# A change to a kernel

A Trainium2 kernel in raw Bass. Each change is traced through the code before it is run; then its result is given, and at the end why.

## The inputs

From the reference program:

~~~python
D_MODEL = 1024
BATCH = 1
SEQ = 512
DEPTH = 1
N_HEADS = 8
HEAD_DIM = 64
ATTN_WIDTH = N_HEADS * HEAD_DIM
MOBA_BLOCK = 256
MOBA_TOPK = 3
Q_CHUNK = 32
SGU_CHUNK = 128
SGU_GROUPS = 8
SGU_WIDTH = D_MODEL // 2
SGU_GROUP_DIM = SGU_WIDTH // SGU_GROUPS
N_BRANCHES = 2
IN_WIDTH = 3 * ATTN_WIDTH + 2 * SGU_WIDTH + N_BRANCHES * D_MODEL
N_EXPERTS = 32
EXPERT_TOPK = 4
D_EXPERT = D_MODEL
SWIGLU_LIMIT = 7.0
SWIGLU_ALPHA = 1.702
ROW_BLOCK = 128
NORM_EPS = 1e-5
kernel_name = "hybrid_moba_gmlp_moe_layer"
_drawn_inputs = setup_inputs
def setup_inputs(seed: int = 0) -> dict:
    key = jax.random.key(seed)
    ks = jax.random.split(key, 20)
    f32 = jnp.float32
    nrm = lambda k, shape, fan_in: jax.random.normal(k, shape, f32) * (fan_in ** -0.5)
    L = DEPTH
    return {
        "x": jax.random.normal(ks[0], (BATCH, SEQ, D_MODEL), f32),
        "mix_norm_g": 1.0 + 0.05 * jax.random.normal(ks[1], (L, D_MODEL), f32),
        "w_in": nrm(ks[2], (L, D_MODEL, IN_WIDTH), D_MODEL),
        "w_attn_out": nrm(ks[3], (L, ATTN_WIDTH, D_MODEL), ATTN_WIDTH),
        "sgu_ln_g": 1.0 + 0.05 * jax.random.normal(ks[4], (L, SGU_WIDTH), f32),
        "sgu_ln_b": 0.01 * jax.random.normal(ks[5], (L, SGU_WIDTH), f32),
        "w_spatial": nrm(ks[6], (L, SGU_GROUPS, SGU_CHUNK, SGU_CHUNK), SGU_CHUNK),
        "b_spatial": 1.0 + 0.01 * jax.random.normal(ks[7], (L, SGU_GROUPS, SGU_CHUNK), f32),
        "w_sgu_out": nrm(ks[8], (L, SGU_WIDTH, D_MODEL), SGU_WIDTH),
        "w_mix_out": nrm(ks[9], (L, D_MODEL, D_MODEL), D_MODEL),
        "ffn_norm_g": 1.0 + 0.05 * jax.random.normal(ks[10], (L, D_MODEL), f32),
        "w_router": nrm(ks[11], (L, D_MODEL, N_EXPERTS), D_MODEL),
        "b_router": 0.01 * jax.random.normal(ks[12], (L, N_EXPERTS), f32),
        "w_gate_up": nrm(ks[13], (L, N_EXPERTS, D_MODEL, 2 * D_EXPERT), D_MODEL),
        "b_gate_up": 0.01 * jax.random.normal(ks[14], (L, N_EXPERTS, 2 * D_EXPERT), f32),
        "w_down": nrm(ks[15], (L, N_EXPERTS, D_EXPERT, D_MODEL), D_EXPERT),
        "b_down": 0.01 * jax.random.normal(ks[16], (L, N_EXPERTS, D_MODEL), f32),
        "final_norm_g": 1.0 + 0.05 * jax.random.normal(ks[17], (D_MODEL,), f32),
    }
def setup_inputs(seed=0):
    import zlib
    import numpy as np
    out = dict(_drawn_inputs(seed))
    spreads = {}
    factors = {'sgu_ln_b': 3.551, 'b_spatial': 3.743, 'b_gate_up': 8.0, 'b_down': 8.0}
    for name, (base, spread) in spreads.items():
        noise = np.random.default_rng([zlib.crc32(name.encode()), seed]).standard_normal(out[name].shape)
        drawn = base * np.exp(spread * noise) if base else spread * noise
        out[name] = jnp.asarray(drawn.astype(out[name].dtype))
    for name, factor in factors.items():
        out[name] = (out[name] * factor).astype(out[name].dtype)
    return out
~~~

## The kernel

This version passes the check below. Parts that the changes do not touch are left out, as marked.

~~~python
from contextlib import ExitStack
import concourse.bass as bass
from concourse import mybir
F32 = mybir.dt.float32
F32R = mybir.dt.float32r
BF16 = mybir.dt.bfloat16
I32 = mybir.dt.int32
U32 = mybir.dt.uint32
ALU = mybir.AluOpType
ACT = mybir.ActivationFunctionType
AX_X = mybir.AxisListType.X
P = 128
D = 1024
KD = D // P
SEQ = 512
TT = SEQ // P
HEADS, HD = 8, 64
ATTN_W = HEADS * HD
SGU_W = D // 2
GROUPS = 8
E = 32
TOPK = 4
EPS = 1e-5
LIMIT, ALPHA = 7.0, 1.702
FAR = -1.0e30
SKIP = 65536.0
PIECE = 2048
N_IN = (3 * ATTN_W + 2 * SGU_W + 2 * D) // 256
N_MIX = N_IN + 2 + 2 + D // 256
RAW_A, SPLIT_A = 3, 2
RAW_B, SPLIT_B = 6, 4
EARLY = RAW_B + 2
PER_E = 12
GU_P = 8
MAX_OVER = (SEQ * TOPK) // (P + 1)
BLOCKS = 48
IDENT, DIST, ROUTE_CONSTS, LATE_CONSTS = 2, 4, 11, 18
CONSTS = 16 * (3 + GROUPS + 1)
assert E + MAX_OVER < BLOCKS and PER_E % RAW_B == 0 and PER_E % SPLIT_B == 0
def build(nc, x, mix_norm_g, w_in, w_attn_out, sgu_ln_g, sgu_ln_b, w_spatial, b_spatial, w_sgu_out, w_mix_out,
          ffn_norm_g, w_router, b_router, w_gate_up, b_gate_up, w_down, b_down, final_norm_g, out):
    ctx = ExitStack()
    with ctx:
        base = -(-nc.sbuf_base // 64) * 64
        count = [0]
        def at(offset, shape, dt, name):
            count[0] += 1
            return nc.alloc_sbuf_tensor_at(name, shape, dt, offset=base + offset)
        K = 1024
        raw = [at(8 * K * s, [P, PIECE], F32, f"raw{s}") for s in range(RAW_A)]
        whi = [at(24 * K + 8 * K * s, [P, PIECE], F32R, f"whi{s}") for s in range(SPLIT_A)]
        wlo = [at(40 * K + 8 * K * s, [P, PIECE], F32R, f"wlo{s}") for s in range(SPLIT_A)]
        h2 = at(56 * K, [P, TT, D], F32, "h2")
        qT = at(56 * K, [P, HEADS // 2, SEQ], F32, "qT")
        kT = at(64 * K, [P, HEADS // 2, SEQ], F32, "kT")
        S0 = 72 * K
        small_at = [S0]
        def small(shape, dt, name):
            n = 1
            for v in shape[1:]:
                n *= v
            size = -(-n * (2 if dt == BF16 else 4) // 64) * 64
            t = at(small_at[0], shape, dt, name)
            small_at[0] += size
            return t
        ident = small([P, P], F32, "ident")
        gcol = small([P, KD], F32, "gcol")
        fcol = small([P, KD], F32, "fcol")
        stat = small([P, 4, 8], F32, "stat")
        bn = small([P, TT, 6], F32, "bn")
        mv = small([P, TT, 2], F32, "mv")
        negmax = small([P, 2, 4], F32, "negmax")
        rowsum = small([P, 2, 4], F32, "rowsum")
        rinv = small([P, 2, 4], F32, "rinv")
        top8 = small([P, TT, 8], F32, "top8")
        idx8 = small([P, TT, 8], U32, "idx8")
        topw = small([P, TT, TOPK], F32, "topw")
        wsum = small([P, TT], F32, "wsum")
        xidx = small([P, BLOCKS], I32, "xidx")
        yidx = small([P, BLOCKS], I32, "yidx")
        expert_of = small([P, BLOCKS], I32, "expert_of")
        n_blocks = small([P, 1], I32, "n_blocks")
        cur_x = small([P, 1], I32, "cur_x")
        cur_y = small([P, 1], I32, "cur_y")
        late = small([P, 16], F32, "late")
        wlate = small([P, TT], F32, "wlate")
        xlast = small([P, 1], F32, "xlast")
        brow = small([P, E], F32, "brow")
        assert small_at[0] <= 76 * K, small_at[0]
        A0 = 76 * K
        xnh = at(A0, [P, KD, SEQ], F32R, "xnh")
        xnl = at(A0 + 16 * K, [P, KD, SEQ], F32R, "xnl")
        gates = at(A0 + 32 * K, [P, 2 * KD, SEQ], F32, "gates")
        x_in = at(A0 + 32 * K, [P, TT, D], F32, "x_in")
        xn = at(A0 + 48 * K, [P, TT, D], F32, "xn")
        v = at(A0 + 64 * K, [P, TT, ATTN_W], F32, "v")
        sgh = at(A0 + 64 * K, [P, 4, SEQ], F32R, "sgh")
        prob = at(A0 + 72 * K, [P, 1280], F32, "prob")
        probT = at(A0 + 77 * K, [P, 1280], F32, "probT")
        sgl = at(A0 + 72 * K, [P, 4, SEQ], F32R, "sgl")
        u = at(A0 + 82 * K, [P, 4, SEQ], F32, "u")
        vv = at(A0 + 90 * K, [P, TT, SGU_W], F32, "vv")
        wsp = at(A0 + 90 * K, [P, GROUPS, P], F32, "wsp")
        ah = at(A0 + 98 * K, [P, HEADS // 2, SEQ], F32R, "ah")
        al = at(A0 + 106 * K, [P, HEADS // 2, SEQ], F32R, "al")
        wspT = at(A0 + 114 * K, [P, GROUPS, P], F32, "wspT")
        dist = at(A0 + 118 * K, [P, SEQ], F32, "dist")
        lng = at(A0 + 120 * K, [P, SGU_W], F32, "lng")
        lnb = at(A0 + 122 * K, [P, SGU_W], F32, "lnb")
        bsp = at(A0 + 124 * K, [P, 4, P], F32, "bsp")
        assert 76 + 126 <= 207
        R0 = A0 + 64 * K
        hn = at(R0, [P, TT, D], F32, "hn")
        hT = at(R0 + 16 * K, [P, KD, SEQ], F32, "hT")
        wr = at(R0 + 32 * K, [P, KD, E], F32, "wr")
        frow = at(A0 + 60 * K, [P, D], F32, "frow")
        rt_at = [0]
        def region(offset):
            rt_at[0] = offset
        def rt(shape, dt, name):
            n = 1
            for w in shape[1:]:
                n *= w
            t = at(rt_at[0], shape, dt, name)
            rt_at[0] += -(-n * (2 if dt == BF16 else 4) // 64) * 64
            return t
        region(R0 + 33 * K)
        iota_e = rt([P, 48], F32, "iota_e")
        iota_s = rt([P, P], F32, "iota_s")
        pcol = rt([P, 1], F32, "pcol")
        kcol = rt([P, 16], F32, "kcol")
        before = rt([P, P], BF16, "before")
# ... lines 133 to 151 left out
        hot_v = rt([P, 16, 96], BF16, "hot_v")
        row = rt([P, 48], F32, "row")
        rnk = rt([P, 48], F32, "rnk")
        skp = rt([P, 48], F32, "skp")
        exf = rt([P, 16], F32, "exf")
# ... lines 157 to 164 left out
        seld = at(A0 + 56 * K + 512, [2 * E, P], F32R, "seld")
        selt = at(A0 + 57 * K, [2 * E, BLOCKS], F32, "selt")
        xgat = at(A0 + 60 * K, [P, D], F32, "xgat")
        B0 = A0 + 64 * K
# ... lines 169 to 183 left out
        ps = ctx.enter_context(nc.psum_tensor("ps", [P, 8, 512], F32))
        hn_dram = nc.dram_tensor("hn_dram", (SEQ, D), F32).ap()
        y_dram = nc.dram_tensor("y_dram", (SEQ * TOPK, D), F32).ap()
        def sem(name):
            return ctx.enter_context(nc.semaphore(name))
# ... lines 189 to 197 left out
        pool_made = sem("pool_made")
        dve_step = sem("dve_step")
# ... lines 200 to 216 left out
        xidx_ready, tables_ready = sem("xidx_ready"), sem("tables_ready")
        exps_in, exps_out = sem("exps_in"), sem("exps_out")
        bias_made = sem("bias_made")
        idx_copied, idx_seen, x_landed, y_stored = sem("idx_copied"), sem("idx_seen"), sem("x_landed"), sem("y_stored")
        selh_made, seld_made = sem("selh_made"), sem("seld_made")
        x_turned, xth_made, xtl_made = sem("x_turned"), sem("xth_made"), sem("xtl_made")
        gu_done, gate_made, up_made, sig_made, gu_mult, hid_made = (
            sem("gu_done"), sem("gate_made"), sem("up_made"), sem("sig_made"), sem("gu_mult"), sem("hid_made"))
# ... lines 225 to 240 left out
        def piece_source(n):
            if n < N_IN:
                return win[n], 8
            if n < N_IN + 2:
                return wao[n - N_IN], 4
            if n < N_IN + 4:
                return wso[n - N_IN - 2], 4
            return wmo[n - N_IN - 4], 8
        def mix_slot(n):
            k = piece_source(n)[1]
            return (whi[n % SPLIT_A][:].rearrange("p (k c) -> p k c", k=k),
                    wlo[n % SPLIT_A][:].rearrange("p (k c) -> p k c", k=k))
# ... lines 253 to 257 left out
        def y_load(i):
            return 2 * (i // 4) + i % 2, i // 2 % 2
        def y_slot(i):
            return (i + 4) % RAW_B
        def wait_task(eng, task):
            if ends_piece[task]:
                eng.wait_ge(piece_used, task_piece[task] + 1)
            else:
                eng.wait_ge(task_done, sum(not x for x in ends_piece[:task + 1]))
# ... lines 267 to 275 left out
        def _(sp):
            def expert_source(e, j):
                if j < GU_P:
                    return w_gate_up[0][e, j * P:(j + 1) * P, :]
                return w_down[0][e, (j - GU_P) * 256:(j - GU_P + 1) * 256, :].rearrange("(p two) c -> p (two c)", two=2)
# ... lines 281 to 314 left out
            def load(turn, j, expert):
                sp.wait_ge(low_made, (turn - 1) * PER_E + (M0 + GU_P + j - RAW_B + 1))
                sp.dma_start(raw_b[j % RAW_B][:], expert_source(expert, j % PER_E)).then_inc(raw_landed[j % RAW_B], 16)
# ... lines 318 to 329 left out
            for i in range(4):
                sp.wait_ge(low_made, nb * PER_E + (M0 + GU_P + i - PER_E - RAW_B + 1))
                sp.dma_start(raw_b[i][:], expert_source(last, GU_P + i)).then_inc(raw_landed[i], 16)
            sp.wait_ge(y_stored, nb * 16)
            for i in range(2 * TT):
                t, half = y_load(i)
# ... lines 336 to 345 left out
            sp.wait_ge(out_stored, 16 * TT)
        @block.gpsimd
        def _(pool):
            made = [0]
            def step(ins, wait=True):
                made[0] += 1
                ins.then_inc(pool_made, 1)
                if wait:
                    pool.wait_ge(pool_made, made[0])
            step(nc.gpsimd.memset(ident[:], 0.0))
            step(nc.gpsimd.affine_select(out=ident[:], in_=ident[:], compare_op=ALU.not_equal, fill=1.0, base=0,
                                         pattern=[[-1, P]], channel_multiplier=1))
            step(nc.gpsimd.iota(dist[:], pattern=[[1, SEQ]], base=-(SEQ - P), channel_multiplier=-1,
                                allow_small_or_imprecise_dtypes=True))
            step(nc.gpsimd.affine_select(out=dist[:], in_=dist[:], compare_op=ALU.is_ge, fill=FAR, base=SEQ - P,
                                         pattern=[[-1, SEQ]], channel_multiplier=1))
            pool.wait_ge(wspT_made, 2)
            nc.gpsimd.affine_select(out=wspT[:], in_=wspT[:], compare_op=ALU.is_ge, fill=0.0, base=0,
                                    pattern=[[0, GROUPS], [1, P]], channel_multiplier=-1).then_inc(wsp_masked, 1)
            pool.wait_ge(piece_used, N_IN + 4)
            pool.dma_start(wr[:], w_router[0].rearrange("(k p) e -> p k e", p=P)).then_inc(wr_loaded, 16)
            for half in range(2):
                pool.dma_start(biasr[half * E:(half + 1) * E, 0:2 * D], b_gate_up[0]).then_inc(bias_loaded, 16)
                pool.dma_start(biasr[half * E:(half + 1) * E, 2 * D:3 * D], b_down[0]).then_inc(bias_loaded, 16)
            step(nc.gpsimd.iota(iota_e[:], pattern=[[1, 48]], base=0, channel_multiplier=0,
                                allow_small_or_imprecise_dtypes=True))
            step(nc.gpsimd.iota(iota_s[:], pattern=[[1, P]], base=0, channel_multiplier=0,
                                allow_small_or_imprecise_dtypes=True))
            step(nc.gpsimd.iota(pcol[:], pattern=[[1, 1]], base=0, channel_multiplier=1,
                                allow_small_or_imprecise_dtypes=True))
            step(nc.gpsimd.iota(kcol[:], pattern=[[1, TT], [TT, TOPK]], base=1, channel_multiplier=0,
                                allow_small_or_imprecise_dtypes=True))
            step(nc.gpsimd.memset(onesb[:], 1.0))
            step(nc.gpsimd.memset(ones_e[:], 1.0))
            step(nc.gpsimd.affine_select(out=before[:], in_=onesb[:], compare_op=ALU.is_gt, fill=0.0, base=0,
                                         pattern=[[1, P]], channel_multiplier=-1))
            pool.wait_ge(ml_made, KD)
            pool.dma_start(frow[:], ffn_norm_g[0].rearrange("(o c) -> o c", o=1).broadcast_to((P, D))).then_inc(frow_loaded, 16)
            step(nc.gpsimd.memset(selt[:], 0.0))
            step(nc.gpsimd.affine_select(out=selt[:], in_=selt[:], compare_op=ALU.not_equal, fill=1.0, base=0,
                                         pattern=[[-1, BLOCKS]], channel_multiplier=1))
            step(nc.gpsimd.affine_select(out=selt[:], in_=selt[:], compare_op=ALU.not_equal, fill=1.0, base=-E,
                                         pattern=[[-1, BLOCKS]], channel_multiplier=1))
            last_token = nc.gpsimd.to_reg(SEQ - 1)
            last_row = nc.gpsimd.to_reg(SEQ * TOPK - 1)
            def gather(b, copies):
                nc.gpsimd.tensor_copy(cur_x[:], xidx[:, bass.ds(b, 1)]).then_inc(idx_copied, 1)
                pool.wait_ge(idx_copied, copies)
                pool.sem_inc(idx_seen, 1)
                pool.indirect_dma_start(out=xgat[:], out_offset=None, in_=hn_dram,
                                        in_offset=bass.IndirectOffsetOnAxis(ap=cur_x[:, 0:1].bitcast(U32), axis=0),
                                        bounds_check=last_token, oob_is_err=False).then_inc(x_landed, 16)
            def scatter(b, copies):
                nc.gpsimd.tensor_copy(cur_y[:], yidx[:, bass.ds(b, 1)]).then_inc(idx_copied, 1)
                pool.wait_ge(idx_copied, copies)
                pool.sem_inc(idx_seen, 1)
                pool.indirect_dma_start(out=y_dram, out_offset=bass.IndirectOffsetOnAxis(ap=cur_y[:, 0:1].bitcast(U32), axis=0),
                                        in_=yb[:], in_offset=None,
                                        bounds_check=last_row, oob_is_err=False).then_inc(y_stored, 16)
            def select(dst, e, signal):
                nc.gpsimd.tensor_copy(dst[:], selt[:, bass.ds(e, 1)].broadcast_to((2 * E, P))).then_inc(signal, 1)
            select(selh, 0, selh_made)
            select(seld, 0, seld_made)
            for t in range(TT):
                pool.wait_ge(hn_made, t + 1)
                pool.dma_start(hn_d[t], hn[:, t, :]).then_inc(hn_stored, 16)
            step(nc.gpsimd.memset(xgat[:], 0.0))
            pool.wait_ge(low_made, M0 + 1)
            for m in (1, 2):
                pool.wait_ge(high_made, M0 + m + 1)
                nc.gpsimd.tensor_tensor(wlo_b[m][:], raw_b[m][:], whi_b[m][:].bitcast(F32), ALU.subtract).then_inc(low_made, 1)
            pool.wait_ge(xidx_ready, 1)
            pool.wait_ge(hn_stored, 16 * TT)
            gather(0, 1)
            pool.wait_ge(x_turned, 1)
            gather(1, 2)
            pool.wait_ge(tables_ready, 1)
            nb = pool.value_load(n_blocks[0:1, 0:1], min_val=E, max_val=E + MAX_OVER)
            step(nc.gpsimd.memset(yb[:], 0.0))
            scatter(nb - 1, 3)
            pool.wait_ge(gu_done, 1)
            select(selh, 1, selh_made)
            pool.dma_start(gfin[:], final_norm_g.rearrange("(o c) -> o c", o=1).broadcast_to((P, D))).then_inc(bias_loaded, 16)
            nc.gpsimd.tensor_copy(xlast[:], xidx[:, bass.ds(nb - 1, 1)]).then_inc(pool_made, 1)
            nc.gpsimd.iota(iota_t[:], pattern=[[1, SEQ]], base=0, channel_multiplier=0,
                           allow_small_or_imprecise_dtypes=True).then_inc(pool_made, 1)
            with pool.Fori(1, nb) as e:
                now = pool.value_load(expert_of[0:1, bass.ds(e, 1)], min_val=0, max_val=E - 1)
                after = pool.value_load(expert_of[0:1, bass.ds(e + 1, 1)], min_val=0, max_val=E - 1)
                pool.wait_ge(x_turned, e + 1)
                pool.wait_ge(x_landed, e * 16 + 16)
                gather(e + 1, e * 2 + 2)
                pool.wait_ge(gu_done, e + 1)
                select(selh, after, selh_made)
                pool.wait_ge(y_made, e)
                scatter(e - 1, e * 2 + 3)
                select(seld, now, seld_made)
                pool.wait_ge(y_stored, e * 16 + 16)
            pool.wait_ge(x_landed, nb * 16 + 16)
        @block.scalar
        def _(act):
            def mix_high(n):
                act.wait_ge(raw_landed[n % RAW_A], 16 * (n // RAW_A + 1))
                if n >= SPLIT_A:
                    act.wait_ge(piece_used, n - SPLIT_A + 1)
                nc.scalar.activation(whi[n % SPLIT_A][:], raw[n % RAW_A][:], ACT.Copy).then_inc(high_made, 1)
            for t in range(TT + 1):
                if t < TT:
                    act.wait_ge(x_loaded[t], 16)
                    nc.scalar.activation(xn[:, t, :], x_in[:, t, :], ACT.Square, accum_out=stat[:, t, 0:1]).then_inc(sum_made, 1)
                if t >= 1:
                    act.wait_ge(mean_made, t)
                    nc.scalar.activation(stat[:, t - 1, 2:3], stat[:, t - 1, 1:2], ACT.Sqrt).then_inc(root_made, 1)
            act.wait_ge(gcol_loaded, 16)
            mix_high(0)
            for k in range(KD):
                act.wait_ge(xT_turned, k + 1)
                nc.scalar.activation(xnh[:, k, :], ps[:, k, :], ACT.Copy, scale=gcol[:, k:k + 1]).then_inc(xnh_made, 1)
            mix_high(1)
            def spatial_weights():
                for c in range(2):
                    act.wait_ge(wsp_turned, c + 1)
                    nc.scalar.activation(wspT[:, 4 * c:4 * c + 4, :], ps[:, 4 + c, :].rearrange("p (g t) -> p g t", g=4),
                                         ACT.Copy).then_inc(wspT_made, 1)
            def evac(task):
                wait_task(act, task)
                n, c = task // 2, task % 2
                src = ps[:, task % 4, :]
                if n < 2:
                    nc.scalar.activation(qT[:, task, :], src, ACT.Copy, scale=HD ** -0.5).then_inc(act_evac, 1)
                elif n < 4:
                    nc.scalar.activation(kT[:, task - 4, :], src, ACT.Copy).then_inc(act_evac, 1)
                elif n < 6:
                    nc.scalar.activation(v[:, 2 * c:2 * c + 2, (n - 4) * 256:(n - 3) * 256],
                                         src.rearrange("p (t d) -> p t d", t=2), ACT.Copy).then_inc(act_evac, 1)
                elif n < 8:
                    nc.scalar.activation(u[:, task - 12, :], src, ACT.Gelu).then_inc(act_evac, 1)
                elif n < 10:
                    nc.scalar.activation(vv[:, 2 * c:2 * c + 2, (n - 8) * 256:(n - 7) * 256],
                                         src.rearrange("p (t d) -> p t d", t=2), ACT.Gelu).then_inc(act_evac, 1)
                else:
                    nc.scalar.activation(gates[:, task - 20, :], src, ACT.Copy).then_inc(act_evac, 1)
            for n in range(N_IN):
                if n >= 1:
                    mix_high(n + 1)
                if n == 1:
                    spatial_weights()
                evac(2 * n)
                ht, hs = n - 10, n - 9
                if ht >= 0:
                    act.wait_ge(prob_turned, ht + 1)
# ... lines 497 to 525 left out
                act.wait_ge(merged, d + 1)
                nc.scalar.activation(xnh[:, d, :], gates[:, d, :], ACT.Copy).then_inc(mh_made, 1)
            mix_high(N_IN + 5)
            mix_high(N_IN + 6)
            act.wait_ge(bias_loaded, 16 * 4)
            nc.scalar.activation(bias[:], biasr[:], ACT.Copy).then_inc(bias_made, 1)
            mix_high(N_IN + 7)
            def high(j, s_raw, turns, free):
                act.wait_ge(raw_landed[s_raw], turns)
                act.wait_ge(piece_used, free)
                nc.scalar.activation(whi_b[j][:], raw_b[s_raw][:], ACT.Copy).then_inc(high_made, 1)
            mix_turns = [16 * len([i for i in range(N_MIX) if i % RAW_A == s]) if s < RAW_A else 0 for s in range(EARLY)]
            def first_high(m):
                high(m % SPLIT_B, m, mix_turns[m] + 16,
                     max(M0 - 2 + m + 1 if m < 2 else M0, M0 + m - SPLIT_B + 1))
            def square(t):
                nc.scalar.activation(hn[:, t, :], h2[:, t, :], ACT.Square, accum_out=stat[:, t, 0:1]).then_inc(h2_sum, 1)
            def turned(half):
                for b in range(4):
                    act.wait_ge(h2_turned, 4 * half + b + 1)
                    nc.scalar.activation(hT[:, 2 * b:2 * b + 2, half * 256:(half + 1) * 256],
                                         ps[:, 4 - 4 * half + b, :].rearrange("p (k s) -> p k s", k=2),
                                         ACT.Copy).then_inc(hT_made, 1)
            act.wait_ge(dve_evac, H2_DONE - 1)
            square(0)
            square(1)
            turned(0)
            first_high(0)
            act.wait_ge(dve_evac, H2_DONE)
            square(2)
            square(3)
            turned(1)
            act.wait_ge(h2_sum, 2 * TT)
            nc.scalar.activation(stat[:, :, 2:3], stat[:, :, 1:2], ACT.Sqrt).then_inc(h2_root, 1)
            act.wait_ge(rinv_made, 1)
            for t in range(TT):
                act.wait_ge(hg_made, t + 1)
                nc.scalar.activation(hn[:, t, :], hn[:, t, :], ACT.Copy, scale=stat[:, t, 3:4]).then_inc(hn_made, 1)
            first_high(1)
            first_high(2)
            first_high(3)
            act.wait_ge(exps_in, 1)
            nc.scalar.activation(topw[:], topw[:], ACT.Exp).then_inc(exps_out, 1)
            def tokens_high(e):
                act.wait_ge(x_turned, e + 1)
                nc.scalar.activation(xth[:], t_ps.rearrange("p (k s) -> p k s", k=KD), ACT.Copy).then_inc(xth_made, 1)
            def hidden_high(e):
                act.wait_ge(hid_turned, e + 1)
                nc.scalar.activation(hth[:], t_ps.rearrange("p (k s) -> p k s", k=KD), ACT.Copy).then_inc(hth_made, 1)
            def sigmoid(e):
                act.wait_ge(gate_made, e + 1)
                nc.scalar.activation(sg[:], gm[:], ACT.Sigmoid, scale=ALPHA).then_inc(sig_made, 1)
            def rows(e):
                act.wait_ge(y_done, e + 1)
                nc.scalar.activation(yb[:], y_ps, ACT.Copy).then_inc(y_made, 1)
            tokens_high(0)
            for m in range(4, GU_P):
                first_high(m)
            def loop_high(e, j):
                s_raw = j % RAW_B
                turns = mix_turns[s_raw] + 16 * (j // RAW_B + 2)
                act.wait_ge(raw_landed[s_raw], (e - 1) * (16 * PER_E // RAW_B) + turns)
                act.wait_ge(piece_used, (e - 1) * PER_E + (M0 + GU_P + j - SPLIT_B + 1))
                nc.scalar.activation(whi_b[(GU_P + j) % SPLIT_B][:], raw_b[s_raw][:], ACT.Copy).then_inc(high_made, 1)
            loop_high(1, 0)
            loop_high(1, 1)
            tokens_high(1)
            sigmoid(0)
            act.wait_ge(tables_ready, 1)
            nb = act.value_load(n_blocks[0:1, 0:1], min_val=E, max_val=E + MAX_OVER)
            act.wait_ge(y_stored, 16)
            with act.Fori(1, nb) as e:
                for j in range(PER_E):
                    loop_high(e, j + 2)
                    if j == 4:
                        hidden_high(e - 1)
                    if j == 8:
                        tokens_high(e + 1)
                    if j == 10:
                        sigmoid(e)
                rows(e - 1)
            loop_high(nb, 2)
            hidden_high(nb - 1)
            loop_high(nb, 3)
            act.wait_ge(y_done, nb)
            nc.scalar.activation(yh[:], y_ps, ACT.Copy).then_inc(yh_made, 1)
            for t in range(TT):
                act.wait_ge(late_added, t + 1)
                nc.scalar.activation(gm[:], h2[:, t, :], ACT.Square, accum_out=stat[:, t, 0:1]).then_inc(fin_sum, 1)
                act.wait_ge(fin_sum, 2 * t + 2)
                nc.scalar.activation(stat[:, t, 2:3], stat[:, t, 1:2], ACT.Sqrt).then_inc(fin_root, 1)
        @block.vector
        def _(dve):
            steps = [0]
            def link(ins):
                steps[0] += 1
                ins.then_inc(dve_step, 1)
                dve.wait_ge(dve_step, steps[0])
            def mix_low(n):
                dve.wait_ge(high_made, n + 1)
                nc.vector.tensor_tensor(wlo[n % SPLIT_A][:], raw[n % RAW_A][:], whi[n % SPLIT_A][:].bitcast(F32),
                                        ALU.subtract).then_inc(low_made, 1)
            for t in range(TT + 1):
                if t < TT:
                    dve.wait_ge(sum_made, t + 1)
                    nc.vector.tensor_scalar(stat[:, t, 1:2], stat[:, t, 0:1], 1.0 / D, EPS, ALU.mult, ALU.add).then_inc(mean_made, 1)
                if t >= 1:
                    dve.wait_ge(root_made, t)
                    link(nc.vector.reciprocal(stat[:, t - 1, 3:4], stat[:, t - 1, 2:3]))
                    nc.vector.tensor_scalar(xn[:, t - 1, :], x_in[:, t - 1, :], stat[:, t - 1, 3:4], None,
                                            ALU.mult).then_inc(xn_made, 1)
            dve.wait_ge(gcol_loaded, 16)
            mix_low(0)
            for k in range(KD):
                dve.wait_ge(xnh_made, k + 1)
                nc.vector.scalar_tensor_tensor(out=xnl[:, k, :], in0=ps[:, k, :], scalar=gcol[:, k:k + 1],
                                               in1=xnh[:, k, :].bitcast(F32), op0=ALU.mult, op1=ALU.subtract).then_inc(xnl_made, 1)
            mix_low(1)
            dve.wait_ge(pool_made, DIST)
            dve.wait_ge(consts_loaded, CONSTS)
            for n in range(N_IN):
                if n >= 1:
                    mix_low(n + 1)
                ht, hs = n - 10, n - 9
                if n == 10:
                    dve.wait_ge(act_evac, 20)
                    for t in range(TT):
                        link(nc.vector.bn_stats(bn[:, t, :], vv[:, t, :]))
                        link(nc.vector.bn_aggr(mv[:, t, :], bn[:, t, :]))
                        nc.vector.tensor_scalar(stat[:, t, 4:5], mv[:, t, 1:2], EPS, None, ALU.add).then_inc(ln_var, 1)
                if n == 11:
                    dve.wait_ge(ln_root, 1)
                    link(nc.vector.reciprocal(stat[:, :, 6:7], stat[:, :, 5:6]))
# ... lines 659 to 685 left out
            def gated_low(g):
                dve.wait_ge(sgh_made, g + 1)
                nc.vector.tensor_tensor(sgl[:, g, :], u[:, g, :], sgh[:, g, :].bitcast(F32), ALU.subtract).then_inc(sgl_made, 1)
# ... lines 689 to 709 left out
            def merged_low(d):
                dve.wait_ge(mh_made, d + 1)
                nc.vector.tensor_tensor(xnl[:, d, :], gates[:, d, :], xnh[:, d, :].bitcast(F32), ALU.subtract).then_inc(ml_made, 1)
# ... lines 713 to 726 left out
            def residual(n, c):
                task = 2 * N_IN + 20 + 2 * n + c
                wait_task(dve, task)
                part = h2[:, 2 * c:2 * c + 2, n * 256:(n + 1) * 256]
                nc.vector.tensor_tensor(part, part, ps[:, task % 4, :].rearrange("p (t d) -> p t d", t=2),
                                        ALU.add).then_inc(dve_evac, 1)
# ... lines 733 to 745 left out
            def low(s, s_raw, number):
                dve.wait_ge(high_made, number)
                nc.vector.tensor_tensor(wlo_b[s][:], raw_b[s_raw][:], whi_b[s][:].bitcast(F32), ALU.subtract).then_inc(low_made, 1)
            def first_low(m, before=0):
                if before:
                    dve.wait_ge(low_made, before)
                low(m % SPLIT_B, m, M0 + m + 1)
            def weighted(t):
                dve.wait_ge(h2_sum, t + 1)
                nc.vector.tensor_tensor(hn[:, t, :], h2[:, t, :], frow[:], ALU.mult).then_inc(hg_made, 1)
            def logits_turned(half):
                dve.wait_ge(lgT_done, half + 1)
                cols = slice(half * 256, (half + 1) * 256)
                nc.vector.tensor_copy(lgT[:, cols], ps[0:E, 4 + 3 * half, cols]).then_inc(lgT_made, 1)
# ... lines 760 to 774 left out
            dve.wait_ge(logits_done, 1)
            dve.wait_ge(pool_made, ROUTE_CONSTS)
            for t in range(TT):
                ins = nc.vector.scalar_tensor_tensor(out=logits[:, t, :], in0=ps[:, 5, t * E:(t + 1) * E], scalar=stat[:, t, 3:4],
# ... lines 779 to 784 left out
                ins = nc.vector.max_index(idx8[:, t, :], top8[:, t, :], logits[:, t, :])
            link(ins)
            idxf3 = idxf[:].rearrange("p (t r) -> p t r", t=TT)
            link(nc.vector.tensor_copy(idxf3, idx8[:, :, 0:TOPK]))
            nc.vector.tensor_tensor(topw[:], top8[:, :, 0:TOPK], top8[:, :, 0:1].broadcast_to((P, TT, TOPK)),
                                    ALU.subtract).then_inc(exps_in, 1)
            link(nc.vector.tensor_tensor(pick[:], idxf[:].unsqueeze(2).broadcast_to((P, 16, E)),
                                         iota_e[:, 0:E].unsqueeze(1).broadcast_to((P, 16, E)), ALU.is_equal))
            with nc.allow_low_precision("zeros and ones are exact in bfloat16"):
                nc.vector.tensor_reduce(chosen[:], pick[:].rearrange("p (t r) e -> p t e r", t=TT), AX_X, ALU.add).then_inc(chosen_made, 1)
            dve.wait_ge(counted, 1)
            link(nc.vector.tensor_tensor(prod[:].rearrange("p (t r) e -> p t r e", t=TT), pick[:].rearrange("p (t r) e -> p t r e", t=TT),
                                         ps[:, 6, 0:TT * E].rearrange("p (t e) -> p t e", t=TT).unsqueeze(2).broadcast_to((P, TT, TOPK, E)),
                                         ALU.mult))
            nc.vector.tensor_reduce(rpos[:], prod[:], AX_X, ALU.add)
            cnt = ps[:, 6, TT * E:TT * E + E]
            link(nc.vector.tensor_scalar(spill[:], cnt, float(P), None, ALU.is_gt))
            for q in (2, 3):
                link(nc.vector.scalar_tensor_tensor(out=spill[:], in0=cnt, scalar=float(P * q), in1=spill[:],
                                                    op0=ALU.is_gt, op1=ALU.add))
            link(nc.vector.tensor_tensor_scan(incl[:], ones_e[:], spill[:], 0.0, ALU.mult, ALU.add))
            link(nc.vector.scalar_tensor_tensor(out=first[:], in0=incl[:], scalar=float(E - 1), in1=spill[:],
                                                op0=ALU.add, op1=ALU.subtract))
            link(nc.vector.tensor_tensor(prod[:], pick[:], first[:].unsqueeze(1).broadcast_to((P, 16, E)), ALU.mult))
            nc.vector.tensor_reduce(rfirst[:], prod[:], AX_X, ALU.add)
            link(nc.vector.tensor_scalar(over[:], rpos[:], float(P), None, ALU.is_ge))
            link(nc.vector.scalar_tensor_tensor(out=lap[:], in0=rpos[:], scalar=float(P * 2), in1=over[:], op0=ALU.is_ge, op1=ALU.add))
            link(nc.vector.scalar_tensor_tensor(out=lap[:], in0=rpos[:], scalar=float(P * 3), in1=lap[:], op0=ALU.is_ge, op1=ALU.add))
            nc.vector.scalar_tensor_tensor(out=rslot[:], in0=lap[:], scalar=-float(P), in1=rpos[:], op0=ALU.mult, op1=ALU.add)
            link(nc.vector.tensor_tensor(rblk[:], lap[:], rfirst[:], ALU.add))
            link(nc.vector.tensor_tensor(rblk[:], rblk[:], idxf[:], ALU.subtract))
            link(nc.vector.tensor_tensor(rblk[:], rblk[:], over[:], ALU.mult))
            link(nc.vector.tensor_tensor(rblk[:], rblk[:], idxf[:], ALU.add))
            nc.vector.tensor_tensor(hot_s[:], rslot[:].unsqueeze(2).broadcast_to((P, 16, P)),
                                    iota_s[:].unsqueeze(1).broadcast_to((P, 16, P)), ALU.is_equal)
            link(nc.vector.tensor_tensor(hot_b[:], rblk[:].unsqueeze(2).broadcast_to((P, 16, 48)),
                                         iota_e[:].unsqueeze(1).broadcast_to((P, 16, 48)), ALU.is_equal))
            nc.vector.tensor_scalar(hot_v[:, :, 0:48], hot_b[:], pcol[:, 0:1], None, ALU.mult)
            nc.vector.tensor_tensor(hot_v[:, :, 48:96], hot_b[:], kcol[:].unsqueeze(2).broadcast_to((P, 16, 48)),
                                    ALU.mult).then_inc(hot_made, 1)
            dve.wait_ge(exps_out, 1)
            link(nc.vector.tensor_reduce(wsum[:], topw[:], AX_X, ALU.add))
            link(nc.vector.reciprocal(wsum[:], wsum[:]))
            link(nc.vector.tensor_tensor(topw[:], topw[:], wsum[:].unsqueeze(2).broadcast_to((P, TT, TOPK)), ALU.mult))
            dve.wait_ge(table_done, 1)
            a_, b_ = ps[:, 7, 0:48], ps[:, 7, 48:96]
            nc.vector.tensor_scalar(skp[:], b_, 0.5, SKIP, ALU.is_lt, ALU.mult)
            link(nc.vector.tensor_scalar(rnk[:], b_, 4.5, None, ALU.is_gt))
            link(nc.vector.scalar_tensor_tensor(out=rnk[:], in0=b_, scalar=8.5, in1=rnk[:], op0=ALU.is_gt, op1=ALU.add))
            link(nc.vector.scalar_tensor_tensor(out=rnk[:], in0=b_, scalar=12.5, in1=rnk[:], op0=ALU.is_gt, op1=ALU.add))
            link(nc.vector.scalar_tensor_tensor(out=row[:], in0=b_, scalar=float(P), in1=skp[:], op0=ALU.mult, op1=ALU.add))
            link(nc.vector.scalar_tensor_tensor(out=row[:], in0=row[:], scalar=-float(P), in1=a_, op0=ALU.add, op1=ALU.add))
            nc.vector.scalar_tensor_tensor(out=xidx[:], in0=rnk[:], scalar=-float(SEQ), in1=row[:], op0=ALU.mult,
                                           op1=ALU.add).then_inc(xidx_ready, 1)
            nc.vector.tensor_copy(yidx[:], row[:])
            link(nc.vector.tensor_tensor(ended[:], incl[:].unsqueeze(1).broadcast_to((P, 16, E)),
                                         iota_e[:, 0:16].unsqueeze(2).broadcast_to((P, 16, E)), ALU.is_le))
            link(nc.vector.tensor_reduce(exf[:], ended[:], AX_X, ALU.add))
            nc.vector.tensor_scalar(expert_of[:, E:BLOCKS], exf[:], float(E - 1), None, ALU.min)
            nc.vector.tensor_copy(expert_of[:, 0:E], iota_e[:, 0:E])
            link(nc.vector.tensor_scalar(nbf[:], incl[:, E - 1:E], float(E), None, ALU.add))
            nc.vector.tensor_copy(n_blocks[:], nbf[:]).then_inc(tables_ready, 1)
            link(nc.vector.tensor_scalar(late[:], rblk[:], nbf[:, 0:1], -1.0, ALU.subtract, ALU.is_equal))
            topw16 = topw[:].rearrange("p t r -> p (t r)")
            link(nc.vector.tensor_tensor(late[:], late[:], topw16, ALU.mult))
            nc.vector.tensor_reduce(wlate[:], late[:].rearrange("p (t r) -> p t r", t=TT), AX_X, ALU.add)
            link(nc.vector.tensor_tensor(topw16, topw16, late[:], ALU.subtract))
            def tokens_low(e):
                dve.wait_ge(xth_made, e + 1)
                nc.vector.tensor_tensor(xtl[:], t_ps.rearrange("p (k s) -> p k s", k=KD), xth[:].bitcast(F32),
                                        ALU.subtract).then_inc(xtl_made, 1)
            def hidden_low(e):
                dve.wait_ge(hth_made, e + 1)
                nc.vector.tensor_tensor(htl[:], t_ps.rearrange("p (k s) -> p k s", k=KD), hth[:].bitcast(F32),
                                        ALU.subtract).then_inc(htl_made, 1)
            def gate(e):
                dve.wait_ge(gu_done, e + 1)
                nc.vector.tensor_scalar(gm[:], gu_ps[:, 0, :], LIMIT, None, ALU.min).then_inc(gate_made, 1)
            def up(e):
                nc.vector.tensor_scalar(um[:], gu_ps[:, 1, :], LIMIT, -LIMIT, ALU.min, ALU.max).then_inc(up_made, 1)
            def product(e):
                dve.wait_ge(up_made, e + 1)
                nc.vector.scalar_tensor_tensor(out=um[:], in0=um[:], scalar=1.0, in1=gm[:], op0=ALU.add,
                                               op1=ALU.mult).then_inc(gu_mult, 1)
            def hidden(e):
                dve.wait_ge(gu_mult, e + 1)
                dve.wait_ge(sig_made, e + 1)
                nc.vector.tensor_tensor(hid[:], um[:], sg[:], ALU.mult).then_inc(hid_made, 1)
            tokens_low(0)
            first_low(3, M0 + 3)
            for m in range(4, 8):
                first_low(m)
            def loop_low(e, j):
                s, s_raw = (GU_P + j) % SPLIT_B, j % RAW_B
                dve.wait_ge(high_made, (e - 1) * PER_E + (M0 + GU_P + j + 1))
                nc.vector.tensor_tensor(wlo_b[s][:], raw_b[s_raw][:], whi_b[s][:].bitcast(F32), ALU.subtract).then_inc(low_made, 1)
            loop_low(1, 0)
            loop_low(1, 1)
            gate(0)
            up(0)
            tokens_low(1)
            nb = dve.value_load(n_blocks[0:1, 0:1], min_val=E, max_val=E + MAX_OVER)
            with dve.Fori(1, nb) as e:
                for j in range(PER_E):
                    loop_low(e, j + 2)
# ... lines 890 to 905 left out
            loop_low(nb, 3)
            dve.wait_ge(pool_made, LATE_CONSTS)
            nc.vector.tensor_scalar(hot_t[:], iota_t[:], xlast[:, 0:1], None, ALU.is_equal).then_inc(hot_t_made, 1)
            def halves_of_last():
                dve.wait_ge(yh_made, 1)
                nc.vector.tensor_tensor(yl[:], y_ps, yh[:].bitcast(F32), ALU.subtract).then_inc(yl_made, 1)
            def final_norm(t):
                dve.wait_ge(fin_sum, 2 * t + 1)
                nc.vector.tensor_scalar(stat[:, t, 1:2], stat[:, t, 0:1], 1.0 / D, EPS, ALU.mult, ALU.add).then_inc(fin_sum, 1)
                dve.wait_ge(fin_root, t + 1)
                link(nc.vector.reciprocal(stat[:, t, 3:4], stat[:, t, 2:3]))
                nc.vector.scalar_tensor_tensor(out=h2[:, t, :], in0=h2[:, t, :], scalar=stat[:, t, 3:4], in1=gfin[:],
                                               op0=ALU.mult, op1=ALU.mult).then_inc(fin_made, 1)
            def add_last(t):
                dve.wait_ge(late_placed, t + 1)
                dve.wait_ge(acc_made, 8 * (t // 2) + 8)
                nc.vector.scalar_tensor_tensor(out=h2[:, t, :], in0=ps[:, 2 * t:2 * t + 2, :].rearrange("p b c -> p (b c)"),
                                               scalar=wlate[:, t:t + 1], in1=h2[:, t, :], op0=ALU.mult,
                                               op1=ALU.add).then_inc(late_added, 1)
# ... lines 925 to 946 left out
        def _(pe):
            def three(out_ap, sta, mov, first, last):
                nc.tensor.matmul(out_ap, sta[0], mov[0], start=first, stop=False)
                nc.tensor.matmul(out_ap, sta[0], mov[1], start=False, stop=False)
                return nc.tensor.matmul(out_ap, sta[1], mov[0], start=False, stop=last)
            def wait_bank(task):
                if task < 4:
                    return
                if task - 4 < 2 * N_IN:
                    pe.wait_ge(act_evac, task - 3)
                else:
                    pe.wait_ge(dve_evac, task - 4 - 2 * N_IN + 1)
            def turned_task(n, c, task, mov, kt, col):
                wait_bank(task)
                hi, lo = mix_slot(n)
                for k in range(kt):
                    if task == 0:
                        pe.wait_ge(xnl_made, k + 1)
                    ins = three(ps[:, task % 4, :], (hi[:, k, col:col + P], lo[:, k, col:col + P]),
                                (mov[0][:, k, :], mov[1][:, k, :]), k == 0, k == kt - 1)
                ins.then_inc(piece_used if ends_piece[task] else task_done, 1)
# ... lines 968 to 980 left out
            def turn_h2(half):
                pe.wait_ge(dve_evac, H2_DONE - 1 + half)
                for b in range(4):
                    for k in (2 * b, 2 * b + 1):
                        for i in range(2):
                            a = (k % 2) * 256 + i * P
                            ins = nc.tensor.transpose(ps[:, 4 - 4 * half + b, a:a + P], h2[:, 2 * half + i, k * P:(k + 1) * P], ident[:])
                    ins.then_inc(h2_turned, 1)
            pe.wait_ge(pool_made, IDENT)
            for t in range(TT):
                pe.wait_ge(xn_made, t + 1)
# ... lines 992 to 995 left out
            def turn_spatial():
                pe.wait_ge(wsp_loaded, 16)
                for c in range(2):
                    for g in range(4):
                        ins = nc.tensor.transpose(ps[:, 4 + c, g * P:(g + 1) * P], wsp[:, 4 * c + g, :], ident[:])
                    ins.then_inc(wsp_turned, 1)
# ... lines 1002 to 1014 left out
            def turn_prob(h):
                pe.wait_ge(prob_made, 4 * h + 4)
                for i in range(TT):
                    for j in range(i + 1):
                        a = pt_at[j] + (i - j) * P
                        ins = nc.tensor.transpose(ps46[:, a:a + P], prob[:, sc_sb[i] + j * P:sc_sb[i] + (j + 1) * P], ident[:])
                ins.then_inc(prob_turned, 1)
            def weigh(h):
                pe.wait_ge(probT_made, h + 1)
                pe.wait_ge(act_evac, 12)
                if h >= 1:
                    pe.wait_ge(al_made, h)
                q = (h % 2) * 64
                for j in range(TT):
                    ins = nc.tensor.matmul(ps[q:q + 64, 7, j * P:SEQ], v[:, j, h * HD:(h + 1) * HD],
                                           probT[:, pt_at[j]:pt_at[j] + SEQ - j * P], start=(j == 0), stop=(j == TT - 1))
                ins.then_inc(head_done, 1)
# ... lines 1032 to 1099 left out
            def turn_tokens(landed, used):
                pe.wait_ge(x_landed, landed)
                pe.wait_ge(htl_made, used) if used is not None else None
                for k in range(KD):
                    ins = nc.tensor.transpose(t_ps[:, k * P:(k + 1) * P], xgat[:, k * P:(k + 1) * P], ident[:])
                ins.then_inc(x_turned, 1)
            def turn_hidden(e, tokens):
                pe.wait_ge(hid_made, e + 1)
                pe.wait_ge(xtl_made, tokens)
                for k in range(KD):
                    a = (k // 2) * 256 + k % 2
                    ins = nc.tensor.transpose(t_ps[:, k * P:(k + 1) * P], hid[:, a:a + 255:2], ident[:])
                ins.then_inc(hid_turned, 1)
            def gate_up_ready(e, tokens):
                pe.wait_ge(xtl_made, tokens)
                if e is not None:
                    pe.wait_ge(gate_made, e)
                    pe.wait_ge(up_made, e)
            def gate_up_bias(sel):
                pe.wait_ge(selh_made, sel)
                for q in range(4):
                    ins = nc.tensor.matmul(ps[:, q, :], selh[:], bias[:, q * 512:(q + 1) * 512], start=False, stop=True)
                ins.then_inc(gu_done, 1)
            def gate_up_piece(j, s, number):
                pe.wait_ge(low_made, number)
                for q in range(4):
                    cols = slice(q * 512, (q + 1) * 512)
                    ins = three(ps[:, q, :], (xth[:, j, :], xtl[:, j, :]), (whi_b[s][:, cols], wlo_b[s][:, cols]),
                                j == 0, False)
                ins.then_inc(piece_used, 1)
            def down_ready(halves):
                pe.wait_ge(htl_made, halves)
            def down_bias(sel):
                pe.wait_ge(seld_made, sel)
                for q in range(2):
                    ins = nc.tensor.matmul(ps[:, 6 + q, :], seld[:], bias[:, 2 * D + q * 512:2 * D + (q + 1) * 512],
                                           start=False, stop=True)
                ins.then_inc(y_done, 1)
            def down_piece(i, s, number):
                pe.wait_ge(low_made, number)
                for two in range(2):
                    k = 2 * i + two
                    for q in range(2):
                        cols = slice(two * D + q * 512, two * D + (q + 1) * 512)
                        ins = three(ps[:, 6 + q, :], (hth[:, k, :], htl[:, k, :]), (whi_b[s][:, cols], wlo_b[s][:, cols]),
                                    k == 0, False)
                ins.then_inc(piece_used, 1)
# ... lines 1147 to 1184 left out
_INS = ["x", "mix_norm_g", "w_in", "w_attn_out", "sgu_ln_g", "sgu_ln_b", "w_spatial", "b_spatial", "w_sgu_out", "w_mix_out",
        "ffn_norm_g", "w_router", "b_router", "w_gate_up", "b_gate_up", "w_down", "b_down", "final_norm_g"]
def kernel(**inputs):
# ... lines 1188 to 1192 left out
    for name in _INS:
        a = np.ascontiguousarray(inputs[name])
        arrays[f"in_{name}"] = a
        args.append(nc.dram_tensor(f"in_{name}", a.shape, mybir.dt.from_np(a.dtype), kind="ExternalInput").ap())
    args.append(nc.dram_tensor("out_0", (1, SEQ, D), F32, kind="ExternalOutput").ap())
# ... lines 1198 to 1201 left out
~~~

## The check

Each version is built for the chip and then run in the instruction-level simulator with its race detector on. The run must end, and the outputs must be finite and agree with the reference within bounds. A version can fail by a data race, a semaphore race, a deadlock, NaN or inf, wrong values, a read of memory that it has not written, or a refusal by the build. The simulator fills memory that was never written with NaN and refuses most reads of bytes that still belong to an earlier tile. The race detector takes semaphore waits and drains, with what follows from them, as order. Queue order serves between TensorE's matmuls and transposes, except in the row-tile case below; on another engine it does not order a compute instruction's write after an earlier compute instruction's read, whatever the distance. It also counts as data races, when nothing orders them, two engines on one PSUM bank and 32-partition quadrant, reads included; two matmuls from different row tiles of one tiling mode into one bank and quadrant; and two Pool instructions in which different Q7 cores both read or both write the same 16 partitions, the cores being counted from each operand's start partition. A wait on an engine's compute instruction covers its earlier compute instructions. Most reads of SBUF or PSUM bytes last written under another tensor's name are refused, padding included.

## Change 1, to the kernel above

~~~diff
--- before.py
+++ after.py
@@ -34,7 +34,7 @@
 GU_P = 8
 MAX_OVER = (SEQ * TOPK) // (P + 1)
 BLOCKS = 48
-IDENT, DIST, ROUTE_CONSTS, LATE_CONSTS = 2, 4, 11, 18
+IDENT, DIST, ROUTE_CONSTS, LATE_CONSTS = 2, 4, 11, 19
 CONSTS = 16 * (3 + GROUPS + 1)
 assert E + MAX_OVER < BLOCKS and PER_E % RAW_B == 0 and PER_E % SPLIT_B == 0
 def build(nc, x, mix_norm_g, w_in, w_attn_out, sgu_ln_g, sgu_ln_b, w_spatial, b_spatial, w_sgu_out, w_mix_out,
@@ -76,7 +76,7 @@
         idx8 = small([P, TT, 8], U32, "idx8")
         topw = small([P, TT, TOPK], F32, "topw")
         wsum = small([P, TT], F32, "wsum")
-        xidx = small([P, BLOCKS], I32, "xidx")
+        xidx = small([P, BLOCKS + 1], I32, "xidx")
         yidx = small([P, BLOCKS], I32, "yidx")
         expert_of = small([P, BLOCKS], I32, "expert_of")
         n_blocks = small([P, 1], I32, "n_blocks")
@@ -409,6 +409,7 @@
             for t in range(TT):
                 pool.wait_ge(hn_made, t + 1)
                 pool.dma_start(hn_d[t], hn[:, t, :]).then_inc(hn_stored, 16)
+            step(nc.gpsimd.memset(xidx[:, BLOCKS:BLOCKS + 1], int(SKIP)))
             step(nc.gpsimd.memset(xgat[:], 0.0))
             pool.wait_ge(low_made, M0 + 1)
             for m in (1, 2):
@@ -429,19 +430,21 @@
             nc.gpsimd.tensor_copy(xlast[:], xidx[:, bass.ds(nb - 1, 1)]).then_inc(pool_made, 1)
             nc.gpsimd.iota(iota_t[:], pattern=[[1, SEQ]], base=0, channel_multiplier=0,
                            allow_small_or_imprecise_dtypes=True).then_inc(pool_made, 1)
+            pool.wait_ge(x_turned, 2)
+            gather(2, 4)
             with pool.Fori(1, nb) as e:
                 now = pool.value_load(expert_of[0:1, bass.ds(e, 1)], min_val=0, max_val=E - 1)
                 after = pool.value_load(expert_of[0:1, bass.ds(e + 1, 1)], min_val=0, max_val=E - 1)
-                pool.wait_ge(x_turned, e + 1)
-                pool.wait_ge(x_landed, e * 16 + 16)
-                gather(e + 1, e * 2 + 2)
                 pool.wait_ge(gu_done, e + 1)
                 select(selh, after, selh_made)
+                pool.wait_ge(x_turned, e + 2)
+                pool.wait_ge(x_landed, e * 16 + 32)
+                gather(e + 2, e * 2 + 3)
                 pool.wait_ge(y_made, e)
-                scatter(e - 1, e * 2 + 3)
+                pool.wait_ge(y_stored, e * 16)
+                scatter(e - 1, e * 2 + 4)
                 select(seld, now, seld_made)
-                pool.wait_ge(y_stored, e * 16 + 16)
-            pool.wait_ge(x_landed, nb * 16 + 16)
+            pool.wait_ge(x_landed, nb * 16 + 32)
         @block.scalar
         def _(act):
             def mix_high(n):
@@ -575,8 +578,9 @@
             def sigmoid(e):
                 act.wait_ge(gate_made, e + 1)
                 nc.scalar.activation(sg[:], gm[:], ACT.Sigmoid, scale=ALPHA).then_inc(sig_made, 1)
-            def rows(e):
+            def rows(e, stored):
                 act.wait_ge(y_done, e + 1)
+                act.wait_ge(y_stored, stored)
                 nc.scalar.activation(yb[:], y_ps, ACT.Copy).then_inc(y_made, 1)
             tokens_high(0)
             for m in range(4, GU_P):
@@ -593,7 +597,6 @@
             sigmoid(0)
             act.wait_ge(tables_ready, 1)
             nb = act.value_load(n_blocks[0:1, 0:1], min_val=E, max_val=E + MAX_OVER)
-            act.wait_ge(y_stored, 16)
             with act.Fori(1, nb) as e:
                 for j in range(PER_E):
                     loop_high(e, j + 2)
@@ -603,7 +606,7 @@
                         tokens_high(e + 1)
                     if j == 10:
                         sigmoid(e)
-                rows(e - 1)
+                rows(e - 1, e * 16)
             loop_high(nb, 2)
             hidden_high(nb - 1)
             loop_high(nb, 3)
@@ -834,7 +837,7 @@
             link(nc.vector.scalar_tensor_tensor(out=rnk[:], in0=b_, scalar=12.5, in1=rnk[:], op0=ALU.is_gt, op1=ALU.add))
             link(nc.vector.scalar_tensor_tensor(out=row[:], in0=b_, scalar=float(P), in1=skp[:], op0=ALU.mult, op1=ALU.add))
             link(nc.vector.scalar_tensor_tensor(out=row[:], in0=row[:], scalar=-float(P), in1=a_, op0=ALU.add, op1=ALU.add))
-            nc.vector.scalar_tensor_tensor(out=xidx[:], in0=rnk[:], scalar=-float(SEQ), in1=row[:], op0=ALU.mult,
+            nc.vector.scalar_tensor_tensor(out=xidx[:, 0:BLOCKS], in0=rnk[:], scalar=-float(SEQ), in1=row[:], op0=ALU.mult,
                                            op1=ALU.add).then_inc(xidx_ready, 1)
             nc.vector.tensor_copy(yidx[:], row[:])
             link(nc.vector.tensor_tensor(ended[:], incl[:].unsqueeze(1).broadcast_to((P, 16, E)),
~~~

### Trace

1. Hunks in order:
   - `LATE_CONSTS` goes from 18 to 19 (a threshold on `pool_made`).
   - `xidx` gains a 49th column.
   - A Pool memset of `xidx[:, 48:49]` to 65536 is added through `step`.
   - `gather(2, 4)` is added before the Pool loop. In the loop the gather becomes block `e + 2` and moves after `select(selh, ...)`, the `y_stored` wait moves ahead of the scatter, and the counts and the final `x_landed` wait change.
   - `rows` gets a `y_stored` wait. `act.wait_ge(y_stored, 16)` before the ACT loop goes, and the call becomes `rows(e - 1, e * 16)`.
   - The DVE write of `xidx` is limited to `0:BLOCKS`.

2. `pool_made` count: ident 2, dist 4, then iota_e, iota_s, pcol, kcol, onesb, ones_e and before give 11. Three selt steps give 14, the new memset 15, xgat 16, yb 17, xlast 18, iota_t 19. DVE waits for 19 before reading `iota_t` and `xlast`. IDENT, DIST and ROUTE_CONSTS come before the addition. Each `step` waits for its own number, and the two uncounted increments follow the last `step`. The count matches.

3. Space and operand of `xidx`: 49 × 4 = 196 bytes round to 256, where 192 stood before. The small region sums to 2688 bytes of 4096, so the assert holds. The memset is Pool on SBUF, int32, 4-byte aligned at byte 192 of the tensor, which is legal. DVE writes columns 0..47 and Pool column 48, so the two writers are disjoint in bytes.

4. Is the widest index in range and written? `MAX_OVER` = 2048 // 129 = 15, so nb is at most 47 and e at most 46. `gather(e + 2)` reads at most column 48, which exists. It was written by the Pool memset, whose `step` wait precedes every gather. Columns 0..47 are read after `xidx_ready`. `expert_of[e + 1]` stays at most 47 of 48.

5. What do the two surplus gathers fetch? Blocks nb and nb+1 are empty. A DVE column for an empty block has b = 0, giving 65536 - 128 = 65408, above `last_token` = 511. Column 48 holds 65536. With `oob_is_err=False` all rows are skipped, and only the semaphore advances.

6. `idx_copied` by hand: gather(0) 1, gather(1) 2, scatter(nb-1) 3, gather(2) 4. At e=1 the gather expects 2+3 = 5 and the scatter 6. At e=2 they expect 7 and 8. At e=nb-1 they expect 2nb+1 and 2nb+2. Each copy adds one, so every wait names exactly its own copy. No printed line waits on `idx_seen`.

7. `cur_x` and `xgat` reuse: can gather(2) overwrite `cur_x` while gather(1)'s DMA still reads it? The preamble has only `pool.wait_ge(x_turned, 2)`. `turn_tokens` issues its transposes after `pe.wait_ge(x_landed, landed)`; the literal arguments are left out, but the second turn consumes gather(1), so its completion at 32 stands before `x_turned` 2, in the same way that gather(1) rests on `x_turned` 1. In the loop both waits are explicit. At e=1, `x_turned` 3 and `x_landed` 48 cover gathers 0, 1, 2. At e=20, 352 covers gathers 0..21. At e=nb-1, (nb+1)·16 covers 0..nb. The Trainium skill's DMA page says only the full increment means that all data has landed and warns about DMAs in flight sharing one semaphore. Here each gather waits for the whole sum before it starts, so that case does not arise.

8. The final Pool wait is `nb * 16 + 32`: gathers 0..nb+1 are nb+2 in number, and (nb+2)·16 agrees. PE's wait before turning block e+1 is not overrun, since gather(e+2) starts only after `x_turned` e+2.

9. Does the new order deadlock? ACT runs `tokens_high(1)` before its loop, so turn 2 is in the preamble and `gather(2, 4)` can pass. It does not need Pool's loop: selh 0 and 1, seld 0 and gather(1) are already issued. In iteration e, ACT runs `tokens_high(e + 1)`, which waits for `x_turned` e+2, so PE's turn of e+1 belongs to iteration e. That turn needs gather(e+1), now issued in Pool iteration e-1, or in the preamble for e=1.

10. Continuing: `gu_done` e+1 needs `selh_made` e+1, which Pool iteration e-1 supplies (iteration 1 takes it from `select(selh, 1)`). The down bias for e-1 needs `seld_made` e, from Pool iteration e-1 or from the first select. Pool's `x_turned` e+2 wait therefore depends on nothing that Pool issues later in iteration e. The PE main loop is left out, but either order of the gate-up bias and the turn fits.

11. `selh` is overwritten only after `gu_done` e+1, and `seld` only after `y_made` e, which follows `y_done` e. The moved lines leave both waits in front of their selects.

12. `yb` and `cur_y`: the removed end-of-iteration wait kept ACT and Pool from overwriting operands of a live scatter. Before scatter(e-1), the scatters issued are the zero one plus 0..e-2, which is e scatters and e·16. Pool now waits exactly that before rewriting `cur_y`: 16 at e=1, 320 at e=20, (nb-1)·16 last. ACT's `rows(e - 1, e * 16)` waits the same before writing `yb`. The removed `act.wait_ge(y_stored, 16)` reappears as `rows(0, 16)`, so the zero scatter also finishes before the first write, and the Pool memset of `yb` precedes that DMA.

13. Can ACT and Pool wait on each other here? `rows(e-1)` waits for scatter(e-2), which needs `y_made` e-1 from the previous ACT iteration. No cycle results. The last scatter reaches nb·16, which SP's `sp.wait_ge(y_stored, nb * 16)` collects before loading y.

14. Gather(nb+1) can still be in flight after the loops, later than any gather was before. It writes no row, and Pool waits for it at the end. Whether a tail buffer lies over `xgat` at A0+60K is in left-out lines; nothing printed after the loop writes there.

15. Weighing: the counts, ranges and slot reuses agree on first, middle and last trips, and no wait was dropped without a replacement. The riskiest new access is the preamble `gather(2, 4)` into `cur_x` and `xgat`, closed by `pool.wait_ge(x_turned, 2)` through PE's `x_landed` wait. The remaining doubt is the unseen tail layout. The forecast is a pass.

Verdict before the run: it passes the check (chance of passing: 86 in 100).

### Result

The version passed the check.

## Why change 1 passed

A near version failed with a data race:

~~~text
RaceCondition: Single-core race (core 0)
WRITE(xidx_72) without proper synchronization with prior op WRITE(xidx_72) which is Pool instruction #33, but this WRITE is only synchronized with Pool instructions through #22.
Prior Instruction I-640 :  PL Memset out=[dt.int32@xidx_72_set:[[49, 128], [1, 49]]] mode=Const constant=65536  update:S[pool_made]++1
[cut]
~~~

From that version to this one:

~~~diff
--- before.py
+++ after.py
@@ -410,5 +410,5 @@
                 pool.wait_ge(hn_made, t + 1)
                 pool.dma_start(hn_d[t], hn[:, t, :]).then_inc(hn_stored, 16)
-            step(nc.gpsimd.memset(xidx[:], int(SKIP)))
+            step(nc.gpsimd.memset(xidx[:, BLOCKS:BLOCKS + 1], int(SKIP)))
             step(nc.gpsimd.memset(xgat[:], 0.0))
             pool.wait_ge(low_made, M0 + 1)
~~~

The easiest place to break was the write to `xidx` from two engines. DVE writes `xidx[:, 0:BLOCKS]` after `dve.wait_ge(pool_made, ROUTE_CONSTS)`, which is 11. The Pool memset is the fifteenth `pool_made` step, and no printed DVE wait before the table write reaches it. `first_low(3, M0 + 3)` waits on Pool increments issued after the memset, but stands later in the DVE stream. Pool's `pool.wait_ge(xidx_ready, 1)` also comes after the memset.

The passing line is `step(nc.gpsimd.memset(xidx[:, BLOCKS:BLOCKS + 1], int(SKIP)))`. It touches only column 48 and DVE only columns 0 to 47, so the two writes need no order. The gathers come after the memset's own `step` wait and after `xidx_ready`.

The near version filled all 49 columns. Its message names that memset, `[[49, 128], [1, 49]]`, as Pool instruction #33, and a later write to `xidx_72` ordered with Pool only through #22. The second writer is likely the DVE table write, as its line is cut. The rule comes from the message: overlapping writes from two engines need synchronization. By the code, a late fill would replace the row indices with 65536 and the gathers would skip those rows; that outcome was not run.

On a chip. No chip run of this version is shown, and a pass in the simulator leaves that open.

The trace in hindsight. The forecast was right. Step 3 decided it: `xidx` columns 0 to 47 belong to DVE and column 48 to Pool, "so the two writers are disjoint in bytes". It did not spell out that the writes are otherwise unordered. Recounts agree: 2688 bytes, `pool_made` 19, highest column 48, `x_landed` (nb+2)·16, `y_stored` nb·16. Steps 7, 9 and 10 rested on left-out PE calls, step 6 left open whether anything waits on `idx_seen`, and step 14 left the tail layout open. The pass settles these for the simulator only.

To carry over. When a padding element is added to a table that another engine fills, check that the initialising write covers only the padding, or that a wait orders it with the other engine's write.
